# A change to a kernel

A Trainium2 kernel in Tile for eight cores. Each change is traced through the code before it is run; then its result is given, and at the end why.

## The inputs

From the reference program:

~~~python
D_MODEL = 1024
BATCH = 1
SEQ = 1024
DEPTH = 1
HEAD_DIM = 64
ATTN_HEADS = 8
ATTN_WIDTH = ATTN_HEADS * HEAD_DIM
ROPE_DIM = HEAD_DIM // 4
ROPE_THETA = 500000.0
DILATED_PATTERNS = ((128, 1), (512, 4), (2048, 16))
HG_HEADS = 4
HG_EXPAND = 128
HG_VDIM = 128
HG_KDIM = HG_HEADS * HG_EXPAND
HG_WIDTH = HG_HEADS * HG_VDIM
HG_CHUNK = 64
MIX_WIDTH = ATTN_WIDTH + HG_WIDTH
IN_SIZES = (ATTN_WIDTH, ATTN_WIDTH, ATTN_WIDTH, HG_KDIM, HG_KDIM, HG_WIDTH, HG_WIDTH)
IN_COLS = sum(IN_SIZES)
D_FF = 2816
EPS = 1e-6
NEG_INF = -1e30
kernel_name = 'hymba_longnet_hgrn2_macaron_block'
_drawn_inputs = setup_float32
def setup_float32(seed: int = 0) -> dict:
    key = jax.random.key(0)
    ks = jax.random.split(key, 20)
    f32 = jnp.float32
    def nrm(k, shape, fan_in):
        return jax.random.normal(k, shape, f32) * (fan_in ** -0.5)
    def gain(k, shape):
        return 1.0 + 0.02 * jax.random.normal(k, shape, f32)
    return {
        'x': jax.random.normal(ks[0], (BATCH, SEQ, D_MODEL), f32),
        'ffn1_norm': gain(ks[1], (DEPTH, D_MODEL)),
        'ffn1_w1': nrm(ks[2], (DEPTH, D_MODEL, D_FF), D_MODEL),
        'ffn1_w3': nrm(ks[3], (DEPTH, D_MODEL, D_FF), D_MODEL),
        'ffn1_w2': nrm(ks[4], (DEPTH, D_FF, D_MODEL), D_FF),
        'mix_norm': gain(ks[5], (DEPTH, D_MODEL)),
        'w_in': nrm(ks[6], (DEPTH, D_MODEL, IN_COLS), D_MODEL),
        'q_norm': gain(ks[7], (DEPTH, HEAD_DIM)),
        'k_norm': gain(ks[8], (DEPTH, HEAD_DIM)),
        'hg_lb_logits': 0.1 * jax.random.normal(ks[9], (DEPTH + 1, HG_KDIM), f32),
        'hg_out_norm': gain(ks[10], (DEPTH, HG_VDIM)),
        'w_out': nrm(ks[11], (DEPTH, MIX_WIDTH, D_MODEL), MIX_WIDTH),
        'ffn2_norm': gain(ks[12], (DEPTH, D_MODEL)),
        'ffn2_w1': nrm(ks[13], (DEPTH, D_MODEL, D_FF), D_MODEL),
        'ffn2_w3': nrm(ks[14], (DEPTH, D_MODEL, D_FF), D_MODEL),
        'ffn2_w2': nrm(ks[15], (DEPTH, D_FF, D_MODEL), D_FF),
    }
def setup_float32(seed=0):
    import zlib
    import numpy as np
    out = dict(_drawn_inputs(seed))
    spreads = {}
    factors = {'ffn1_norm': 5.018,
     'mix_norm': 3.17,
     'q_norm': 8.0,
     'k_norm': 8.0,
     'hg_out_norm': 6.46,
     'ffn2_norm': 7.812}
    for name, (base, spread) in spreads.items():
        noise = np.random.default_rng([zlib.crc32(name.encode()), seed]).standard_normal(out[name].shape)
        drawn = base * np.exp(spread * noise) if base else spread * noise
        out[name] = __import__('jax').numpy.asarray(drawn.astype(out[name].dtype))
    for name, factor in factors.items():
        out[name] = (out[name] * factor).astype(out[name].dtype)
    return out
def setup_inputs():
    return {k: jnp.asarray(v).astype(jnp.bfloat16) for k, v in setup_float32(0).items()}
~~~

## The kernel

This version passes the check below.

~~~python
import math
import ml_dtypes
import numpy as np
import concourse.bass as bass
import concourse.tile as tile
from concourse import mybir
from concourse.libnrt import PhysicalAddress, get_dma_mask_from_physical
from concourse.replica_groups import logical_to_physical_core_id
BF = mybir.dt.bfloat16
F32 = mybir.dt.float32
ALU = mybir.AluOpType
ACTF = mybir.ActivationFunctionType
GROUP = [list(range(8))]
EPS = 1e-6
S = 1024
D = 1024
FL = 1408
NJ = FL // 128
def input_shard_spec():
    return {
        "ffn1_w1": (None, None, "hbm"),
        "ffn1_w3": (None, None, "hbm"),
        "ffn1_w2": (None, "hbm", None),
        "ffn2_w1": (None, None, "hbm"),
        "ffn2_w3": (None, None, "hbm"),
        "ffn2_w2": (None, "hbm", None),
    }
def _constants():
    bf = ml_dtypes.bfloat16
    c = {}
    blk = np.kron(np.eye(2), np.ones((64, 64)))
    rot = np.zeros((128, 128), np.float32)
    for b in (0, 64):
        for i in range(8):
            rot[b + i + 8, b + i] = -1.0
            rot[b + i, b + i + 8] = 1.0
    s_, t_ = np.meshgrid(np.arange(128), np.arange(128), indexing="ij")
    mask = (s_ // 64 == t_ // 64) & (s_ <= t_)
    c["pack"] = np.concatenate([blk, rot, mask], axis=1).astype(bf)
    inv = np.float32(500000.0) ** (-np.arange(0, 16, 2, dtype=np.float32) / np.float32(16))
    ang = np.arange(S, dtype=np.float32)[None, :] * inv[:, None].astype(np.float32)
    c["rope"] = np.concatenate([np.concatenate([f(ang)] * 2) for f in (np.cos, np.sin)], axis=1).astype(np.float32)
    d = np.arange(128)[:, None] - (np.arange(S)[None, :] - 896)
    cnt = (
        ((d >= 0) & (d <= 128)).astype(np.float64)
        + ((d >= 0) & (d <= 512) & (d % 4 == 0))
        + ((d >= 0) & (d % 16 == 0))
    )
    c["logc"] = np.where(cnt > 0, np.log(np.maximum(cnt, 1)), -1e30).astype(np.float32)
    return c
def kernel(tc, ins, outs):
    nc = tc.nc
    out = outs[0]
    con = {k: nc.inline_tensor(v, name="c_" + k) for k, v in _constants().items()}
    with tc.sbuf_pool(name="sb", bufs=1) as sb, tc.sbuf_pool(name="wk", bufs=1) as wk, \
            tc.psum_pool(name="ps", bufs=1) as pp:
        with tc.manual_schedule(engines={mybir.EngineType.SP, mybir.EngineType.Pool}):
            _body(tc, nc, ins, out, con, sb, wk, pp)
def _body(tc, nc, ins, out, con, sb, wk, pp):
    mm, act, dve, pool = nc.tensor.matmul, nc.scalar.activation, nc.vector, nc.gpsimd
    cnt = [0]
    def nm(s):
        cnt[0] += 1
        return f"{s}{cnt[0]}"
    BANKS = {"bk": 3, "n": 2, "mx": 3}
    def psum(shape, tag, dt=F32):
        return pp.tile(shape, dt, name=nm(tag), tag=tag, bufs=BANKS[tag])
    def tmp(shape, dt, tag, bufs=1):
        return wk.tile(shape, dt, name=nm(tag), tag=tag, bufs=bufs)
    w_in = ins["w_in"]
    pid = nc.sync.partition_id()
    par = (pid // 2) * 2 + 1 - pid % 2
    head = pid // 2
    recvY = [sb.tile([128, 512], BF, name=f"recvY{c}") for c in range(2)]
    hA = [wk.tile([128, 8, 512], BF, name=f"hA{c}", tag=f"hA{c}", bufs=1) for c in range(2)]
    mr = [sb.tile([128, 8, 64], BF, name=f"mr{c}") for c in range(2)]
    h2 = [sb.tile([128, 2, 8, 64], BF, name=f"h2{c}") for c in range(2)]
    recvZ = [sb.tile([64, 1024], BF, name=f"recvZ{c}") for c in range(2)]
    PIECES = (((0, 512), (512, 512)), ((0, 512), (512, 256), (768, 256)))
    oAll = [[nc.dram_tensor(f"oAll{c}{o}", [8, 64, w], BF) for o, w in PIECES[c]] for c in range(2)]
    shared = [t[:] for t in recvY + hA + mr] + [t[:, 1] for t in h2] + [t[:] for t in recvZ]
    shared += [o[:, :, :] for c in range(2) for o in oAll[c]]
    nwr = sb.tile([32, 128], BF, name="nwr")
    ident = sb.tile([128, 128], BF, name="ident")
    pack = sb.tile([128, 3, 128], BF, name="pack")
    blk, rotT, mask = (pack[:, i] for i in range(3))
    rope = sb.tile([128, 2, S], F32, name="rope")
    cos, sin = rope[:, 0], rope[:, 1]
    logc = sb.tile([128, S], F32, name="logc")
    onesb = sb.tile([128, 128], BF, name="onesb")
    ones = sb.tile([128, 128], BF, name="ones")
    eps = sb.tile([128, 1], F32, name="eps")
    one1 = sb.tile([128, 1], F32, name="one1")
    nwa = sb.tile([8, 128], BF, name="nwa")
    nc.scalar.dma_start(out=nwa[:], in_=ins["ffn1_norm"][0].rearrange("(k p) -> k p", p=128))
    xo = tmp([128, 2, D], BF, "k4", 2)
    x3 = ins["x"][0].rearrange("(c r) d -> c r d", c=2)
    apid = nc.scalar.partition_id()
    apar = (apid // 2) * 2 + 1 - apid % 2
    nc.sync.dma_start(out=xo[:, 0], in_=x3[:, bass.ds(pid * 64, 64), :])
    nc.scalar.dma_start(out=xo[:, 1], in_=x3[:, bass.ds(apar * 64, 64), :])
    nc.scalar.preload_act_table_set("natural_log_exp_and_others")
    pool.memset(ident[:], 0.0)
    pool.affine_select(out=ident[:], in_=ident[:], compare_op=ALU.not_equal, fill=1.0, base=0,
                       pattern=[[-1, 128]], channel_multiplier=1)
    dve.memset(nwr[:], 0.0)
    dve.memset(ones[:], 1.0)
    dve.memset(onesb[:], 1.0)
    dve.memset(onesb[0:64], 0.0)
    dve.memset(eps[:], EPS)
    dve.memset(one1[:], 1.0)
    ahead = apid // 2
    nc.scalar.dma_start(out=nwr[25:27, :], in_=ins["hg_lb_logits"][:, bass.ds(ahead * 128, 128)])
    for i, n in ((1, "mix_norm"), (2, "ffn2_norm")):
        pool.dma_start(out=nwr[i * 8:(i + 1) * 8, :], in_=ins[n][0].rearrange("(k p) -> k p", p=128))
    pool.dma_start(out=nwr[24:25, 0:64], in_=ins["q_norm"][0:1, :])
    pool.dma_start(out=nwr[24:25, 64:128], in_=ins["k_norm"][0:1, :])
    pool.dma_start(out=nwr[27:28, :], in_=ins["hg_out_norm"][0:1, :])
    pool.dma_start(out=nwr[28:29, 0:64], in_=ins["hg_out_norm"][0:1, 64:128])
    pool.dma_start(out=nwr[28:29, 64:128], in_=ins["hg_out_norm"][0:1, 0:64])
    qT = sb.tile([128, S], BF, name="qT")
    kT = sb.tile([128, S], BF, name="kT")
    va = sb.tile([128, 8, 64], BF, name="va")
    ibd = sb.tile([128, 8, 2, 64], BF, name="ibd")
    itk = sb.tile([128, 8, 64], BF, name="itk")
    stf = [sb.tile([128, 9, 64], F32, name="stf0")] * 2
    pool.memset(ibd[:], 0.0)
    pool.memset(stf[0][:, 0], 0.0)
    pool.memset(rope[:, 0], 1.0)
    pool.memset(rope[:, 1], 0.0)
    ident2 = sb.tile([128, 128], BF, name="ident2")
    CB = ((0, 256), (256, 384), (640, 384), (1024, 384))
    FW = {1: {}, 2: {}}
    def load_up(n, bi):
        o, w = CB[bi]
        for nmw in ("w1", "w3"):
            t = wk.tile([128, 8, w], BF, name=nm(nmw), tag=f"{nmw}b{bi}", bufs=1)
            nc.sync.dma_start(
                out=t[:], in_=ins[f"ffn{n}_{nmw}"][0, :, o:o + w].rearrange("(k p) f -> p k f", p=128))
            for jj in range(w // 128):
                FW[n][nmw, o // 128 + jj] = t[:, :, jj * 128:(jj + 1) * 128]
    def load_down(n):
        w2 = wk.tile([128, NJ, D], BF, name=nm("w2"), tag="w2", bufs=1)
        for d0 in (0, 512):
            nc.sync.dma_start(
                out=w2[:, :, d0:d0 + 512],
                in_=ins[f"ffn{n}_w2"][0, :, d0:d0 + 512].rearrange("(j p) d -> p j d", p=128))
        FW[n]["w2"] = w2
    for bi in range(4):
        load_up(1, bi)
    load_down(1)
    def col_slice(t, lo, base, n):
        nc.sync.dma_start(out=t[:, :, lo:lo + n],
                          in_=w_in[0, :, bass.ds(base, n)].rearrange("(k p) f -> p k f", p=128))
    wqk = sb.tile([128, 8, 128], BF, name="wqk")
    whf = sb.tile([128, 8, 128], BF, name="whf")
    whq = sb.tile([128, 8, 128], BF, name="whq")
    wvi = sb.tile([128, 8, 128], BF, name="wvi")
    tick = sb.tile([1, 8], BF, name="tick")
    col_slice(wqk, 0, pid * 64, 64)
    col_slice(wqk, 64, pid * 64 + 512, 64)
    col_slice(whf, 0, head * 128 + 2048, 128)
    def after(i, ap):
        nc.sync.dma_start(out=tick[:, i:i + 1], in_=ap)
    nw = sb.tile([128, 32], F32, name="nw")
    na = sb.tile([128, 8], F32, name="na")
    xT = sb.tile([128, 8, 128], BF, name="xT")
    xw = tmp([128, 8, 256], BF, "xw")
    sq1 = tmp([128, 8, 256], BF, "k4", 2)
    hx = tmp([128, 8, 256], BF, "hx")
    nap = psum([128, 8], "n", BF)
    nc.tensor.transpose(nap[:], nwa[:], ident[0:8, 0:8])
    dve.tensor_copy(na[:], nap[:])
    for g in range(4):
        tp = psum([128, 2, 256], "bk", BF)
        for kk in range(2):
            for o in range(2):
                k = g * 2 + kk
                nc.tensor.transpose(tp[:, kk, o * 128:(o + 1) * 128], xo[:, o, k * 128:(k + 1) * 128], ident[:])
        for kk in range(2):
            k = g * 2 + kk
            dve.tensor_scalar(xw[:, k], tp[:, kk], na[:, k:k + 1], None, ALU.mult)
        act(sq1[:, g * 2:g * 2 + 2], tp[:], ACTF.Square)
        act(xT[:, g * 2:g * 2 + 2], tp[:, :, 0:128], ACTF.Copy)
    def rstd_from(ss, shape, n, rtag="nf"):
        r = tmp(shape, F32, rtag, 7 if rtag == "f512" else 3)
        act(r[:], ss, ACTF.Ln, scale=1.0 / n, bias=eps[0:shape[0]])
        act(r[:], r[:], ACTF.Exp, scale=-0.5)
        return r
    ssp = psum([128, 256], "n")
    for k in range(8):
        mm(ssp[:], ones[:], sq1[:, k], start=(k == 0), stop=(k == 7))
    r1 = rstd_from(ssp[:], [128, 256], D)
    for g in range(4):
        gs = slice(g * 2, g * 2 + 2)
        dve.tensor_tensor(hx[:, gs], xw[:, gs], r1[:].unsqueeze(1).to_broadcast([128, 2, 256]), ALU.mult)
    def swiglu(h1, h3, dst, shape):
        xc = tmp(shape, F32, "sg", 4)
        e = tmp(shape, F32, "sg", 4)
        dve.tensor_scalar(xc[:], h1, -40.0, None, ALU.max)
        act(e[:], xc[:], ACTF.Exp, scale=-1.0)
        act(e[:], e[:], ACTF.Ln, bias=one1[:])
        act(e[:], e[:], ACTF.Exp, scale=-1.0)
        dve.tensor_tensor(xc[:], xc[:], e[:], ALU.mult)
        dve.tensor_tensor(dst, xc[:], h3, ALU.mult)
    with tc.collective(replica_groups=GROUP, shared_outs=shared, sems=20) as cc:
        sems = list(cc.sems)
        def pair_send(dst, src):
            s_ = sems.pop()
            n = 0
            for arm in tc.SwitchCoreId([mybir.EngineType.Pool], n=128):
                pa = PhysicalAddress.from_phys(logical_to_physical_core_id(arm.logical ^ 1, arm.node_id_4))
                m = get_dma_mask_from_physical(arm.pa.phys, pa.phys)
                n = max(n, bin(m).count("1"))
                cc.remote_dma(dst, src, remote_sem=s_, pid=pa.pnc, routing_id=pa.rid, dma_engine_mask=m)
            cc.wait_inc(s_, n, acquire=[dst])
        def bcast(dst, src, repeat=None, rearrange=None):
            s_ = sems.pop()
            kw = {"repeat": repeat} if repeat else {"rearrange": rearrange}
            inc = cc.remote_dma_broadcast_einops(dst, src, remote_sem=s_, **kw)
            cc.wait_inc(s_, inc, acquire=[dst])
        a1 = tmp([128, NJ, 256], BF, "a")
        a1v = a1[:].rearrange("p j (o c t) -> p j c o t", o=2, c=2)
        xTv = xT[:].rearrange("p k (c t) -> p c k t", c=2)
        hxv = hx[:].rearrange("p k (o c t) -> p k c o t", o=2, c=2)
        def up1(j):
            src = xw if j < 2 else hx
            ph = psum([128, 2, 256], "bk")
            for i, w in enumerate(("w1", "w3")):
                for k in range(8):
                    mm(ph[:, i], FW[1][w, j][:, k], src[:, k], start=(k == 0), stop=(k == 7))
            if j < 2:
                hr = tmp([128, 2, 256], F32, "nf", 3)
                dve.tensor_tensor(hr[:], ph[:], r1[:].unsqueeze(1).to_broadcast([128, 2, 256]), ALU.mult)
                ph = hr
            swiglu(ph[:, 0], ph[:, 1], a1[:, j], [128, 256])
        def up_chunk(n, j0, j1, rhs, dst):
            nj = j1 - j0
            ph = psum([128, nj, 2, 2, 64], "bk")
            for jj in range(nj):
                for i, w in enumerate(("w1", "w3")):
                    for k in range(8):
                        mm(ph[:, jj, i], FW[n][w, j0 + jj][:, k], rhs(k), start=(k == 0), stop=(k == 7))
            swiglu(ph[:, :, 0], ph[:, :, 1], dst, [128, nj, 2, 64])
        for j in range(2):
            up1(j)
        nwp = psum([128, 32], "n", BF)
        nc.tensor.transpose(nwp[:], nwr[:], ident[0:32, 0:32])
        dve.tensor_copy(nw[:], nwp[:])
        qkw = sb.tile([128, 1], F32, name="qkw")
        dve.tensor_scalar(qkw[0:64], nw[0:64, 24:25], 0.125, None, ALU.mult)
        dve.tensor_copy(qkw[64:128], nw[64:128, 24:25])
        lbd = sb.tile([128, 4], F32, name="lbd")
        dve.tensor_tensor(lbd[:, 0:1], nw[:, 26:27], nw[:, 25:26], ALU.subtract)
        dve.tensor_scalar(lbd[:, 0:1], lbd[:, 0:1], 40.0, -40.0, ALU.min, ALU.max)
        act(lbd[:, 1:2], lbd[:, 0:1], ACTF.Exp, scale=-1.0)
        act(lbd[:, 1:2], lbd[:, 1:2], ACTF.Ln, bias=one1[:])
        dve.tensor_tensor(lbd[:, 2:3], lbd[:, 0:1], lbd[:, 1:2], ALU.add)
        lb = sb.tile([128, 1], F32, name="lb")
        lnk = sb.tile([128, 1], F32, name="lnk")
        act(lb[:], lbd[:, 2:3], ACTF.Exp, scale=-1.0)
        dve.tensor_scalar(lnk[:], lbd[:, 1:2], -1.0, None, ALU.mult)
        dve.tensor_scalar(ident2[:], ident[:], 2.0, None, ALU.mult)
        for j in range(2, 8):
            up1(j)
        JA = ((8, 10), (10, 11))
        def up1c(c):
            for j0, j1 in JA:
                up_chunk(1, j0, j1, lambda k: hxv[:, k, c], a1v[:, j0:j1, c])
        x1 = [sb.tile([128, 8, 64], F32, name=f"x1{c}") for c in range(2)]
        ysend = [tmp([128, 8, 64], BF, "b512", 7) for c in range(2)]
        def w2_part(c):
            ys = []
            for g in range(2):
                y = psum([128, 4, 2, 64], "bk")
                for d in range(4):
                    for j in range(NJ):
                        mm(y[:, d], FW[1]["w2"][:, j, (g * 4 + d) * 128:(g * 4 + d + 1) * 128], a1v[:, j, c],
                           start=(j == 0), stop=(j == NJ - 1))
                gs = slice(g * 4, g * 4 + 4)
                act(ysend[c][:, gs], y[:, :, 1], ACTF.Copy)
                dve.scalar_tensor_tensor(x1[c][:, gs], y[:, :, 0], 0.5, xTv[:, c, gs], ALU.mult, ALU.add)
            pair_send(recvY[c][:], ysend[c][:].rearrange("p k t -> p (k t)"))
        def norm_own(src, dst, wcol):
            xw_ = tmp([128, 8, 64], F32, "nf", 3)
            sq = tmp([128, 8, 64], BF, "nb", 4)
            act(sq[:], src, ACTF.Square)
            dve.tensor_tensor(xw_[:], src, nw[:, wcol:wcol + 8].unsqueeze(2).to_broadcast([128, 8, 64]), ALU.mult)
            ss = psum([128, 64], "n")
            for k in range(8):
                mm(ss[:], ones[:], sq[:, k], start=(k == 0), stop=(k == 7))
            r = rstd_from(ss[:], [128, 64], D)
            dve.tensor_tensor(dst, xw_[:], r[:].unsqueeze(1).to_broadcast([128, 8, 64]), ALU.mult)
        hS = [sb.tile([128, 8, 64], BF, name=f"hS{c}") for c in range(2)]
        def mixnorm(c):
            dve.scalar_tensor_tensor(x1[c][:], recvY[c][:].rearrange("p (k t) -> p k t", k=8), 0.5, x1[c][:],
                                     ALU.mult, ALU.add)
            norm_own(x1[c][:], hS[c][:], 8)
            bcast(hA[c][:], hS[c][:].rearrange("p k t -> p (k t)"), repeat="R p f -> S p R f")
        up1c(0)
        w2_part(0)
        after(0, recvY[0][0:1, 0:1])
        col_slice(whq, 0, head * 128 + 1536, 128)
        col_slice(wvi, 0, pid * 64 + 1024, 64)
        col_slice(wvi, 64, pid * 64 + 2560, 64)
        nc.sync.dma_start(out=pack[:], in_=con["pack"].rearrange("p (i m) -> p i m", i=3))
        for b in (0, 64):
            nc.sync.dma_start(out=rope[b:b + 16], in_=con["rope"].rearrange("p (i m) -> p i m", i=2))
        wg = [None, None]
        mixnorm(0)
        up1c(1)
        w2_part(1)
        after(1, recvY[1][0:1, 0:1])
        for i, w in enumerate(("w1", "w3")):
            wg[i] = wk.tile([128, 8, 256], BF, name=f"wg{i}", tag=f"{w}b0", bufs=1)
            nc.sync.dma_start(out=wg[i][:], in_=w_in[0, :, 3072 + 256 * i:3328 + 256 * i].rearrange(
                "(k p) f -> p k f", p=128))
        nc.sync.dma_start(out=logc[:], in_=con["logc"][:, :])
        mixnorm(1)
        after(2, hA[1][0:1, 0, 0:1])
        wo = wk.tile([128, 8, D], BF, name="wo", tag="w2", bufs=1)
        for q in range(2):
            nc.sync.dma_start(out=wo[q * 64:q * 64 + 64],
                              in_=ins["w_out"][0, q * 512:q * 512 + 512, :].rearrange("(r p) d -> p r d", p=64))
        load_up(2, 0)
        gate = [sb.tile([128, 4, 2, 64], BF, name=f"gate{c}") for c in range(2)]
        H = slice(64, 128)
        def gate_part(c):
            pg = psum([128, 4, 64], "n")
            for h in range(4):
                for k in range(8):
                    mm(pg[:, h], wg[h // 2][:, k, (h % 2) * 128:(h % 2 + 1) * 128], hS[c][:, k], start=(k == 0), stop=(k == 7))
            xc = tmp([128, 4, 2, 64], F32, "nf", 3)
            e = tmp([128, 4, 2, 64], F32, "nf", 3)
            for s in range(2):
                dve.tensor_scalar(xc[H, :, s], pg[s * 64:(s + 1) * 64], -40.0, None, ALU.max)
            act(e[H], xc[H], ACTF.Exp, scale=-1.0)
            act(e[H], e[H], ACTF.Ln, bias=one1[H])
            act(e[H], e[H], ACTF.Exp, scale=-1.0)
            for s in range(2):
                hc = nw[H, 28 - s:29 - s]
                dve.scalar_tensor_tensor(gate[c][H, :, s], xc[H, :, s], hc, e[H, :, s], ALU.mult, ALU.mult)
        ms = [sb.tile([128, 8, 64], BF, name=f"ms{c}") for c in range(2)]
        def proj(c, w):
            p = psum([128, 512], "bk")
            hv = hA[c][:].rearrange("p r (k t) -> p k r t", k=8)
            for k in range(8):
                mm(p[:], w[:, k], hv[:, k], start=(k == 0), stop=(k == 7))
            return p
        def qk_post(c, p):
            cs = slice(c * 512, (c + 1) * 512)
            qw = tmp([128, 512], BF, "b512", 7)
            qsq = tmp([128, 512], BF, "b512", 7)
            act(qw[:], p[:], ACTF.Copy, scale=qkw[:])
            act(qsq[:], p[:], ACTF.Square)
            pss = psum([128, 512], "mx")
            mm(pss[:], blk, qsq[:], start=True, stop=True)
            prt = psum([128, 512], "mx")
            mm(prt[:], rotT, qw[:], start=True, stop=True)
            rs = rstd_from(pss[:], [128, 512], 64, "f512")
            t1 = tmp([128, 512], F32, "f512", 7)
            t2 = tmp([128, 512], F32, "f512", 7)
            dve.scalar_tensor_tensor(t1[:], p[:], qkw[:], cos[:, cs], ALU.mult, ALU.mult)
            dve.tensor_tensor(t2[:], prt[:], sin[:, cs], ALU.mult)
            dve.tensor_tensor(t1[:], t1[:], t2[:], ALU.add)
            dve.tensor_tensor(t1[:], t1[:], rs[:], ALU.mult)
            dve.tensor_copy(qT[0:64, cs], t1[0:64])
            dve.tensor_tensor(qT[64:128, cs], t1[0:64], qT[0:64, cs], ALU.subtract)
            dve.tensor_copy(kT[64:128, cs], t1[64:128])
            act(kT[0:64, cs], t1[64:128], ACTF.Copy)
        def vi_post(c, p):
            vi = tmp([128, 512], BF, "b512", 7)
            act(vi[:], p[:], ACTF.Copy)
            tp = psum([128, 4, 128], "mx", BF)
            for i in range(4):
                nc.tensor.transpose(tp[:, i], vi[:, i * 128:(i + 1) * 128], ident[:])
            ks = slice(c * 4, c * 4 + 4)
            dve.tensor_copy(va[:, ks], tp[:, :, 0:64])
            dve.tensor_copy(itk[:, ks], tp[:, :, 64:128])
            act(ibd[0:64, ks, 0], tp[0:64, :, 64:128], ACTF.Copy)
            act(ibd[64:128, ks, 1], tp[64:128, :, 64:128], ACTF.Copy)
        def hg_elem(c, pf, pq):
            xc = tmp([128, 512], F32, "f512", 7)
            l1 = tmp([128, 512], F32, "f512", 7)
            l2 = tmp([128, 512], F32, "f512", 7)
            G = tmp([128, 512], F32, "f512", 7)
            dve.tensor_scalar(xc[:], pf[:], -40.0, None, ALU.max)
            act(l2[:], xc[:], ACTF.Exp, scale=-1.0)
            act(l1[:], l2[:], ACTF.Ln, bias=one1[:])
            act(l2[:], l2[:], ACTF.Ln, scale=lb[:], bias=one1[:])
            for i in range(8):
                s_ = slice(i * 64, (i + 1) * 64)
                dve.tensor_tensor_scan(G[:, s_], l2[:, s_], l1[:, s_], 0.0, ALU.add, ALU.subtract)
            dec = tmp([128, 8], F32, "hdec", 2)
            Gv = G[:].rearrange("p (c t) -> p c t", t=64)
            act(dec[:], Gv[:, :, 63], ACTF.Exp)
            dve.tensor_tensor(l1[:], l1[:], xc[:], ALU.add)
            dve.tensor_tensor(l1[:], l1[:], G[:], ALU.add)
            kin = tmp([128, 512], BF, "b512", 7)
            act(kin[:], l1[:], ACTF.Exp, scale=-1.0, bias=lnk[:])
            act(l2[:], G[:], ACTF.Exp)
            qd = tmp([128, 512], BF, "b512", 7)
            dve.tensor_tensor(qd[:], pq[:], l2[:], ALU.mult)
            kdec = tmp([128, 8, 64], BF, "b512", 7)
            dve.tensor_tensor(kdec[:], kin[:].rearrange("p (c t) -> p c t", t=64),
                              dec[:].unsqueeze(2).to_broadcast([128, 8, 64]), ALU.mult)
            return qd, kin, kdec, dec
        def hg_core(c, qd, kin, kdec, dec):
            pa = psum([128, 4, 128], "mx")
            for i in range(4):
                mm(pa[:, i], kin[:, i * 128:(i + 1) * 128], qd[:, i * 128:(i + 1) * 128], start=True, stop=True)
            am = tmp([128, 4, 128], BF, "b512", 7)
            dve.tensor_tensor(am[:], pa[:], mask.unsqueeze(1).to_broadcast([128, 4, 128]), ALU.mult)
            pk = psum([128, 4, 128], "mx", BF)
            for i in range(4):
                nc.tensor.transpose(pk[:, i], kdec[:, 2 * i:2 * i + 2].rearrange("p c t -> p (c t)"), ident[:])
            kd = tmp([128, 4, 128], BF, "b512", 7)
            act(kd[:], pk[:], ACTF.Copy)
            pst = psum([128, 4, 2, 64], "mx")
            for i in range(4):
                mm(pst[:, i], kd[:, i], ibd[:, c * 4 + i], start=True, stop=True)
            if c:
                dve.tensor_copy(stf[c][:, 0], stf[0][:, 8])
            for n in range(8):
                dve.scalar_tensor_tensor(stf[c][:, n + 1], stf[c][:, n], dec[:, n:n + 1],
                                         pst[:, n // 2, n % 2], ALU.mult, ALU.add)
            pv = tmp([128, 8, 64], BF, "b512", 7)
            dve.tensor_copy(pv[:], stf[c][:, 0:8])
            po = psum([64, 512], "mx")
            with tc.manual_schedule(engines={mybir.EngineType.PE}):
                for i in range(4):
                    mm(po[:, i * 128:(i + 1) * 128], itk[:, c * 4 + i], am[:, i], start=True, stop=False,
                       skip_group_check=True)
                    for n in (2 * i, 2 * i + 1):
                        t = slice(n * 64, n * 64 + 64)
                        mm(po[:, t], pv[:, n], qd[:, t], start=False, stop=True, skip_group_check=True)
            dve.tensor_copy(ms[c][64:128], po[:].rearrange("p (s t) -> p s t", t=64))
        def attn(c, i):
            qt = c * 4 + i
            nk = (qt + 1) * 128
            T = tmp([128, 1024], F32, "k4", 2)
            m = tmp([128, 2], F32, "am", 2)
            lo = 896 - 128 * qt
            for h, n0 in enumerate(range(0, nk, 512)):
                n1 = min(nk, n0 + 512)
                pS = psum([128, 512], "mx")
                mm(pS[:, :n1 - n0], qT[:, qt * 128:(qt + 1) * 128], kT[:, n0:n1], start=True, stop=True)
                dve.tensor_tensor_reduce(T[:, n0:n1], pS[:, :n1 - n0], logc[:, lo + n0:lo + n1], 1.0,
                                         m[:, 0:1] if h else -1e30, ALU.add, ALU.max, accum_out=m[:, h:h + 1])
            m = m[:, 1:2] if nk > 512 else m[:, 0:1]
            dve.tensor_scalar(m, m, -1.0, None, ALU.mult)
            P = tmp([128, 1024], BF, "aP", 2)
            den = tmp([128, 1], F32, "ad", 2)
            act(P[:, :nk], T[:, :nk], ACTF.Exp, bias=m, accum_out=den[:])
            dve.reciprocal(den[:], den[:])
            dg = tmp([128, 128], BF, "adg", 2)
            dve.tensor_scalar(dg[:], ident[:], den[:], None, ALU.mult)
            PT = tmp([128, 8, 128], BF, "aPT", 2)
            for k0 in range(0, qt + 1, 4):
                k1 = min(qt + 1, k0 + 4)
                pt = psum([128, 4, 128], "mx")
                for k in range(k0, k1):
                    mm(pt[:, k - k0], P[:, k * 128:(k + 1) * 128], dg[:], start=True, stop=True)
                dve.tensor_copy(PT[:, k0:k1], pt[:, :k1 - k0])
            po = psum([64, 2, 64], "mx")
            for k in range(qt + 1):
                mm(po[:].rearrange("p s t -> p (s t)"), va[:, k], PT[:, k], start=(k == 0), stop=(k == qt))
            act(ms[c][0:64, 2 * i:2 * i + 2], po[:], ACTF.Copy)
        x2 = x1
        x2bt = tmp([128, 2, 8, 128], BF, "hx")
        x2b = [x2bt[:, c] for c in range(2)]
        for c in range(2):
            pool.memset(x2b[c][:, :, 64:128], 0.0)
        def a2a(c):
            bcast(mr[c][:], ms[c][:], rearrange="R p S f -> S p R f")
        def owner(c):
            rec = mr[c][H].rearrange("p (h s) t -> p h s t", s=2)
            rsq = tmp([128, 4, 2, 64], BF, "nb", 4)
            act(rsq[:], mr[c][:].rearrange("p (h s) t -> p h s t", s=2), ACTF.Square)
            dve.tensor_tensor(rec, rec, gate[c][H], ALU.mult)
            ss = psum([128, 4, 64], "n")
            for s in range(2):
                mm(ss[:], onesb[:], rsq[:, :, s], start=(s == 0), stop=(s == 1))
            rr = rstd_from(ss[:], [128, 4, 64], 128)
            mx = tmp([128, 8, 64], BF, "nb", 4)
            act(mx[0:64], mr[c][0:64], ACTF.Copy)
            dve.tensor_tensor(mx[H].rearrange("p (h s) t -> p h s t", s=2), rec,
                              rr[H].unsqueeze(2).to_broadcast([64, 4, 2, 64]), ALU.mult)
            xw2 = tmp([128, 8, 64], F32, "nf", 3)
            sq = tmp([128, 8, 64], BF, "nb", 4)
            for g in range(2):
                gs = slice(g * 4, g * 4 + 4)
                po = psum([128, 4, 64], "n")
                for d in range(4):
                    for r in range(8):
                        mm(po[:, d], wo[:, r, (g * 4 + d) * 128:(g * 4 + d + 1) * 128], mx[:, r],
                           start=(r == 0), stop=(r == 7))
                dve.tensor_tensor(x2[c][:, gs], po[:], x1[c][:, gs], ALU.add)
                act(sq[:, gs], x2[c][:, gs], ACTF.Square)
                dve.tensor_tensor(xw2[:, gs], x2[c][:, gs],
                                  nw[:, 16 + g * 4:20 + g * 4].unsqueeze(2).to_broadcast([128, 4, 64]), ALU.mult)
            ss = psum([128, 64], "n")
            for k in range(8):
                mm(ss[:], ones[:], sq[:, k], start=(k == 0), stop=(k == 7))
            r = rstd_from(ss[:], [128, 64], D)
            dve.tensor_tensor(h2[c][:, 0], xw2[:], r[:].unsqueeze(1).to_broadcast([128, 8, 64]), ALU.mult)
            pair_send(h2[c][:, 1], h2[c][:, 0])
            pool.tensor_copy(x2b[c][:, :, 0:64], x2[c][:])
        a2t = tmp([128, 2, NJ, 2, 64], BF, "a")
        a2 = [a2t[:, c] for c in range(2)]
        def up2(c):
            for j0 in range(0, NJ, 2):
                j1 = min(NJ, j0 + 2)
                up_chunk(2, j0, j1, lambda k: h2[c][:, :, k], a2[c][:, j0:j1])
        def down2(c, pi):
            o, w = PIECES[c][pi]
            pz = psum([128, w], "bk")
            for d in range(w // 128):
                mm(pz[:, d * 128:(d + 1) * 128], x2b[c][:, o // 128 + d], ident2[:], start=(d == 0), stop=True,
                   skip_group_check=True)
            for j in range(NJ):
                mm(pz[:], a2[c][:, j].rearrange("p o t -> p (o t)"), FW[2]["w2"][:, j, o:o + w],
                   start=False, stop=(j == NJ - 1), skip_group_check=True)
            zs = tmp([128, w], BF, "ob", 3)
            act(zs[64:128], pz[64:128], ACTF.Copy, scale=0.5)
            rz = recvZ[c][:, o:o + w]
            pair_send(rz, zs[64:128])
            ob = tmp([64, w], BF, "ob", 3)
            dve.scalar_tensor_tensor(ob[:], pz[0:64], 0.5, rz, ALU.mult, ALU.add)
            dst = oAll[c][pi]
            bcast(dst[:, :, :], ob[:], repeat="R p f -> S R p f")
            nc.sync.dma_start(
                out=out[0, c * 512:(c + 1) * 512, o:o + w].rearrange("(r p) d -> r p d", p=64), in_=dst[:, :, :])
        def mix(c):
            pqk = proj(c, wqk)
            qk_post(c, pqk)
            pf = proj(c, whf)
            pq = proj(c, whq)
            hg = hg_elem(c, pf, pq)
            pvi = proj(c, wvi)
            vi_post(c, pvi)
            hg_core(c, *hg)
            for i in range(4):
                attn(c, i)
            a2a(c)
        gate_part(0)
        gate_part(1)
        mix(0)
        after(3, mr[0][0:1, 0, 0:1])
        load_up(2, 1)
        load_up(2, 2)
        owner(0)
        after(4, h2[0][0:1, 1, 0, 0:1])
        load_up(2, 3)
        mix(1)
        owner(1)
        load_down(2)
        up2(0)
        up2(1)
        for c in range(2):
            for pi in range(len(PIECES[c])):
                down2(c, pi)
~~~

## The check

Each version is built for the chip and then run in the instruction-level simulator with its race detector on. The run must end, and the outputs must be finite and agree with the reference within bounds. A version can fail by a data race, a semaphore race, a deadlock, NaN or inf, wrong values, a read of memory that it has not written, or a refusal by the build. The simulator fills memory that was never written with NaN and refuses most reads of bytes that still belong to an earlier tile. Tile gives a tile its slot at its first write; tiles of one tag take their slots in the order in which the code first writes them, while other ready work may be reordered; a deadlock over slots is found when the kernel is built. The race detector takes semaphore waits and drains, with what follows from them, as order. Queue order serves between TensorE's matmuls and transposes, except in the row-tile case below; on another engine it does not order a compute instruction's write after an earlier compute instruction's read, whatever the distance. It also counts as data races, when nothing orders them, two engines on one PSUM bank and 32-partition quadrant, reads included; two matmuls from different row tiles of one tiling mode into one bank and quadrant; and two Pool instructions in which different Q7 cores both read or both write the same 16 partitions, the cores being counted from each operand's start partition. A wait on an engine's compute instruction covers its earlier compute instructions. Most reads of SBUF or PSUM bytes last written under another tensor's name are refused, padding included.

## Change 1, to the kernel above

~~~diff
--- before.py
+++ after.py
@@ -54,7 +54,7 @@
     con = {k: nc.inline_tensor(v, name="c_" + k) for k, v in _constants().items()}
     with tc.sbuf_pool(name="sb", bufs=1) as sb, tc.sbuf_pool(name="wk", bufs=1) as wk, \
             tc.psum_pool(name="ps", bufs=1) as pp:
-        with tc.manual_schedule(engines={mybir.EngineType.SP, mybir.EngineType.Pool}):
+        with tc.manual_schedule():
             _body(tc, nc, ins, out, con, sb, wk, pp)
 def _body(tc, nc, ins, out, con, sb, wk, pp):
     mm, act, dve, pool = nc.tensor.matmul, nc.scalar.activation, nc.vector, nc.gpsimd
@@ -62,7 +62,7 @@
     def nm(s):
         cnt[0] += 1
         return f"{s}{cnt[0]}"
-    BANKS = {"bk": 3, "n": 2, "mx": 3}
+    BANKS = {"bk": 3, "n": 1, "mx": 4}
     def psum(shape, tag, dt=F32):
         return pp.tile(shape, dt, name=nm(tag), tag=tag, bufs=BANKS[tag])
     def tmp(shape, dt, tag, bufs=1):
@@ -316,13 +316,6 @@
             nc.sync.dma_start(out=wg[i][:], in_=w_in[0, :, 3072 + 256 * i:3328 + 256 * i].rearrange(
                 "(k p) f -> p k f", p=128))
         nc.sync.dma_start(out=logc[:], in_=con["logc"][:, :])
-        mixnorm(1)
-        after(2, hA[1][0:1, 0, 0:1])
-        wo = wk.tile([128, 8, D], BF, name="wo", tag="w2", bufs=1)
-        for q in range(2):
-            nc.sync.dma_start(out=wo[q * 64:q * 64 + 64],
-                              in_=ins["w_out"][0, q * 512:q * 512 + 512, :].rearrange("(r p) d -> p r d", p=64))
-        load_up(2, 0)
         gate = [sb.tile([128, 4, 2, 64], BF, name=f"gate{c}") for c in range(2)]
         H = slice(64, 128)
         def gate_part(c):
@@ -347,30 +340,40 @@
             for k in range(8):
                 mm(p[:], w[:, k], hv[:, k], start=(k == 0), stop=(k == 7))
             return p
-        def qk_post(c, p):
+        st = [{}, {}]
+        def qk_a(c):
+            d = st[c]
             cs = slice(c * 512, (c + 1) * 512)
-            qw = tmp([128, 512], BF, "b512", 7)
-            qsq = tmp([128, 512], BF, "b512", 7)
-            act(qw[:], p[:], ACTF.Copy, scale=qkw[:])
-            act(qsq[:], p[:], ACTF.Square)
+            p = proj(c, wqk)
+            d["qw"] = tmp([128, 512], BF, "b512", 7)
+            d["qsq"] = tmp([128, 512], BF, "b512", 7)
+            act(d["qw"][:], p[:], ACTF.Copy, scale=qkw[:])
+            act(d["qsq"][:], p[:], ACTF.Square)
+            d["t1"] = tmp([128, 512], F32, "f512", 7)
+            dve.scalar_tensor_tensor(d["t1"][:], p[:], qkw[:], cos[:, cs], ALU.mult, ALU.mult)
+        def qk_b(c):
+            d = st[c]
+            cs = slice(c * 512, (c + 1) * 512)
             pss = psum([128, 512], "mx")
-            mm(pss[:], blk, qsq[:], start=True, stop=True)
+            mm(pss[:], blk, d["qsq"][:], start=True, stop=True)
             prt = psum([128, 512], "mx")
-            mm(prt[:], rotT, qw[:], start=True, stop=True)
+            mm(prt[:], rotT, d["qw"][:], start=True, stop=True)
             rs = rstd_from(pss[:], [128, 512], 64, "f512")
-            t1 = tmp([128, 512], F32, "f512", 7)
+            t1 = d["t1"]
             t2 = tmp([128, 512], F32, "f512", 7)
-            dve.scalar_tensor_tensor(t1[:], p[:], qkw[:], cos[:, cs], ALU.mult, ALU.mult)
             dve.tensor_tensor(t2[:], prt[:], sin[:, cs], ALU.mult)
             dve.tensor_tensor(t1[:], t1[:], t2[:], ALU.add)
             dve.tensor_tensor(t1[:], t1[:], rs[:], ALU.mult)
+            act(kT[0:64, cs], t1[64:128], ACTF.Copy)
             dve.tensor_copy(qT[0:64, cs], t1[0:64])
+            dve.tensor_copy(kT[64:128, cs], t1[64:128])
             dve.tensor_tensor(qT[64:128, cs], t1[0:64], qT[0:64, cs], ALU.subtract)
-            dve.tensor_copy(kT[64:128, cs], t1[64:128])
-            act(kT[0:64, cs], t1[64:128], ACTF.Copy)
-        def vi_post(c, p):
-            vi = tmp([128, 512], BF, "b512", 7)
+        def vi_a(c):
+            p = proj(c, wvi)
+            vi = st[c]["vi"] = tmp([128, 512], BF, "b512", 7)
             act(vi[:], p[:], ACTF.Copy)
+        def vi_b(c):
+            vi = st[c]["vi"]
             tp = psum([128, 4, 128], "mx", BF)
             for i in range(4):
                 nc.tensor.transpose(tp[:, i], vi[:, i * 128:(i + 1) * 128], ident[:])
@@ -379,63 +382,80 @@
             dve.tensor_copy(itk[:, ks], tp[:, :, 64:128])
             act(ibd[0:64, ks, 0], tp[0:64, :, 64:128], ACTF.Copy)
             act(ibd[64:128, ks, 1], tp[64:128, :, 64:128], ACTF.Copy)
-        def hg_elem(c, pf, pq):
+        def hf_a(c):
+            d = st[c]
+            pf = proj(c, whf)
             xc = tmp([128, 512], F32, "f512", 7)
-            l1 = tmp([128, 512], F32, "f512", 7)
-            l2 = tmp([128, 512], F32, "f512", 7)
-            G = tmp([128, 512], F32, "f512", 7)
+            l1 = d["l1"] = tmp([128, 512], F32, "f512", 7)
+            l2 = d["l2"] = tmp([128, 512], F32, "f512", 7)
             dve.tensor_scalar(xc[:], pf[:], -40.0, None, ALU.max)
             act(l2[:], xc[:], ACTF.Exp, scale=-1.0)
             act(l1[:], l2[:], ACTF.Ln, bias=one1[:])
             act(l2[:], l2[:], ACTF.Ln, scale=lb[:], bias=one1[:])
+            pool.tensor_tensor(xc[:], l1[:], xc[:], ALU.add)
+            d["lx"] = xc
+        def hq_a(c):
+            d = st[c]
+            pq = proj(c, whq)
+            d["hq"] = tmp([128, 512], F32, "f512", 7)
+            act(d["hq"][:], pq[:], ACTF.Copy)
+        def hf_b(c):
+            d = st[c]
+            l1, l2, lx = d["l1"], d["l2"], d["lx"]
+            G = tmp([128, 512], F32, "f512", 7)
             for i in range(8):
                 s_ = slice(i * 64, (i + 1) * 64)
                 dve.tensor_tensor_scan(G[:, s_], l2[:, s_], l1[:, s_], 0.0, ALU.add, ALU.subtract)
-            dec = tmp([128, 8], F32, "hdec", 2)
+            dec = d["dec"] = tmp([128, 8], F32, "hdec", 2)
             Gv = G[:].rearrange("p (c t) -> p c t", t=64)
+            act(l2[:], G[:], ACTF.Exp)
             act(dec[:], Gv[:, :, 63], ACTF.Exp)
-            dve.tensor_tensor(l1[:], l1[:], xc[:], ALU.add)
-            dve.tensor_tensor(l1[:], l1[:], G[:], ALU.add)
-            kin = tmp([128, 512], BF, "b512", 7)
-            act(kin[:], l1[:], ACTF.Exp, scale=-1.0, bias=lnk[:])
-            act(l2[:], G[:], ACTF.Exp)
-            qd = tmp([128, 512], BF, "b512", 7)
-            dve.tensor_tensor(qd[:], pq[:], l2[:], ALU.mult)
-            kdec = tmp([128, 8, 64], BF, "b512", 7)
+            dve.tensor_tensor(lx[:], lx[:], G[:], ALU.add)
+            kin = d["kin"] = tmp([128, 512], BF, "b512", 7)
+            act(kin[:], lx[:], ACTF.Exp, scale=-1.0, bias=lnk[:])
+            qd = d["qd"] = tmp([128, 512], BF, "b512", 7)
+            dve.tensor_tensor(qd[:], d["hq"][:], l2[:], ALU.mult)
+            kdec = d["kdec"] = tmp([128, 8, 64], BF, "b512", 7)
             dve.tensor_tensor(kdec[:], kin[:].rearrange("p (c t) -> p c t", t=64),
                               dec[:].unsqueeze(2).to_broadcast([128, 8, 64]), ALU.mult)
-            return qd, kin, kdec, dec
-        def hg_core(c, qd, kin, kdec, dec):
+        def core1(c):
+            d = st[c]
+            kin, qd, kdec = d["kin"], d["qd"], d["kdec"]
             pa = psum([128, 4, 128], "mx")
             for i in range(4):
                 mm(pa[:, i], kin[:, i * 128:(i + 1) * 128], qd[:, i * 128:(i + 1) * 128], start=True, stop=True)
-            am = tmp([128, 4, 128], BF, "b512", 7)
+            am = d["am"] = tmp([128, 4, 128], BF, "b512", 7)
             dve.tensor_tensor(am[:], pa[:], mask.unsqueeze(1).to_broadcast([128, 4, 128]), ALU.mult)
             pk = psum([128, 4, 128], "mx", BF)
             for i in range(4):
                 nc.tensor.transpose(pk[:, i], kdec[:, 2 * i:2 * i + 2].rearrange("p c t -> p (c t)"), ident[:])
-            kd = tmp([128, 4, 128], BF, "b512", 7)
+            kd = d["kd"] = tmp([128, 4, 128], BF, "b512", 7)
             act(kd[:], pk[:], ACTF.Copy)
+        def core2(c):
+            d = st[c]
+            dec = d["dec"]
             pst = psum([128, 4, 2, 64], "mx")
             for i in range(4):
-                mm(pst[:, i], kd[:, i], ibd[:, c * 4 + i], start=True, stop=True)
+                mm(pst[:, i], d["kd"][:, i], ibd[:, c * 4 + i], start=True, stop=True)
             if c:
                 dve.tensor_copy(stf[c][:, 0], stf[0][:, 8])
             for n in range(8):
                 dve.scalar_tensor_tensor(stf[c][:, n + 1], stf[c][:, n], dec[:, n:n + 1],
                                          pst[:, n // 2, n % 2], ALU.mult, ALU.add)
-            pv = tmp([128, 8, 64], BF, "b512", 7)
-            dve.tensor_copy(pv[:], stf[c][:, 0:8])
+            pv = d["pv"] = tmp([128, 8, 64], BF, "b512", 7)
+            act(pv[:], stf[c][:, 0:8], ACTF.Copy)
+        def core3(c):
+            d = st[c]
+            qd, pv = d["qd"], d["pv"]
             po = psum([64, 512], "mx")
-            with tc.manual_schedule(engines={mybir.EngineType.PE}):
-                for i in range(4):
-                    mm(po[:, i * 128:(i + 1) * 128], itk[:, c * 4 + i], am[:, i], start=True, stop=False,
-                       skip_group_check=True)
-                    for n in (2 * i, 2 * i + 1):
-                        t = slice(n * 64, n * 64 + 64)
-                        mm(po[:, t], pv[:, n], qd[:, t], start=False, stop=True, skip_group_check=True)
+            for i in range(4):
+                mm(po[:, i * 128:(i + 1) * 128], itk[:, c * 4 + i], d["am"][:, i], start=True, stop=False,
+                   skip_group_check=True)
+                for n in (2 * i, 2 * i + 1):
+                    t = slice(n * 64, n * 64 + 64)
+                    mm(po[:, t], pv[:, n], qd[:, t], start=False, stop=True, skip_group_check=True)
             dve.tensor_copy(ms[c][64:128], po[:].rearrange("p (s t) -> p s t", t=64))
-        def attn(c, i):
+        def att_s(c, i):
             qt = c * 4 + i
             nk = (qt + 1) * 128
             T = tmp([128, 1024], F32, "k4", 2)
@@ -452,16 +472,29 @@
             P = tmp([128, 1024], BF, "aP", 2)
             den = tmp([128, 1], F32, "ad", 2)
             act(P[:, :nk], T[:, :nk], ACTF.Exp, bias=m, accum_out=den[:])
+            st[c]["P", i] = P, den
+        def att_d(c, i):
+            P, den = st[c]["P", i]
             dve.reciprocal(den[:], den[:])
-            dg = tmp([128, 128], BF, "adg", 2)
+            dg = st[c]["dg", i] = tmp([128, 128], BF, "adg", 2)
             dve.tensor_scalar(dg[:], ident[:], den[:], None, ALU.mult)
-            PT = tmp([128, 8, 128], BF, "aPT", 2)
+        def att_t(c, i):
+            qt = c * 4 + i
+            P, den = st[c]["P", i]
+            dg = st[c]["dg", i]
+            PT = st[c]["PT", i] = tmp([128, 8, 128], BF, "aPT", 2)
             for k0 in range(0, qt + 1, 4):
                 k1 = min(qt + 1, k0 + 4)
                 pt = psum([128, 4, 128], "mx")
                 for k in range(k0, k1):
                     mm(pt[:, k - k0], P[:, k * 128:(k + 1) * 128], dg[:], start=True, stop=True)
-                dve.tensor_copy(PT[:, k0:k1], pt[:, :k1 - k0])
+                if k0:
+                    act(PT[:, k0:k1], pt[:, :k1 - k0], ACTF.Copy)
+                else:
+                    dve.tensor_copy(PT[:, k0:k1], pt[:, :k1 - k0])
+        def att_v(c, i):
+            qt = c * 4 + i
+            PT = st[c]["PT", i]
             po = psum([64, 2, 64], "mx")
             for k in range(qt + 1):
                 mm(po[:].rearrange("p s t -> p (s t)"), va[:, k], PT[:, k], start=(k == 0), stop=(k == qt))
@@ -473,24 +506,28 @@
             pool.memset(x2b[c][:, :, 64:128], 0.0)
         def a2a(c):
             bcast(mr[c][:], ms[c][:], rearrange="R p S f -> S p R f")
-        def owner(c):
+        def own_a(c):
+            d = st[c]
             rec = mr[c][H].rearrange("p (h s) t -> p h s t", s=2)
             rsq = tmp([128, 4, 2, 64], BF, "nb", 4)
             act(rsq[:], mr[c][:].rearrange("p (h s) t -> p h s t", s=2), ACTF.Square)
-            dve.tensor_tensor(rec, rec, gate[c][H], ALU.mult)
+            mg = tmp([128, 4, 2, 64], F32, "nf", 3)
+            dve.tensor_tensor(mg[H], rec, gate[c][H], ALU.mult)
             ss = psum([128, 4, 64], "n")
             for s in range(2):
                 mm(ss[:], onesb[:], rsq[:, :, s], start=(s == 0), stop=(s == 1))
             rr = rstd_from(ss[:], [128, 4, 64], 128)
-            mx = tmp([128, 8, 64], BF, "nb", 4)
+            mx = d["mx"] = tmp([128, 8, 64], BF, "nb", 4)
             act(mx[0:64], mr[c][0:64], ACTF.Copy)
-            dve.tensor_tensor(mx[H].rearrange("p (h s) t -> p h s t", s=2), rec,
+            dve.tensor_tensor(mx[H].rearrange("p (h s) t -> p h s t", s=2), mg[H],
                               rr[H].unsqueeze(2).to_broadcast([64, 4, 2, 64]), ALU.mult)
+        def own_b(c):
+            mx = st[c]["mx"]
             xw2 = tmp([128, 8, 64], F32, "nf", 3)
             sq = tmp([128, 8, 64], BF, "nb", 4)
             for g in range(2):
                 gs = slice(g * 4, g * 4 + 4)
-                po = psum([128, 4, 64], "n")
+                po = psum([128, 4, 64], "mx")
                 for d in range(4):
                     for r in range(8):
                         mm(po[:, d], wo[:, r, (g * 4 + d) * 128:(g * 4 + d + 1) * 128], mx[:, r],
@@ -499,6 +536,9 @@
                 act(sq[:, gs], x2[c][:, gs], ACTF.Square)
                 dve.tensor_tensor(xw2[:, gs], x2[c][:, gs],
                                   nw[:, 16 + g * 4:20 + g * 4].unsqueeze(2).to_broadcast([128, 4, 64]), ALU.mult)
+            st[c]["own"] = xw2, sq
+        def own_c(c):
+            xw2, sq = st[c]["own"]
             ss = psum([128, 64], "n")
             for k in range(8):
                 mm(ss[:], ones[:], sq[:, k], start=(k == 0), stop=(k == 7))
@@ -508,10 +548,9 @@
             pool.tensor_copy(x2b[c][:, :, 0:64], x2[c][:])
         a2t = tmp([128, 2, NJ, 2, 64], BF, "a")
         a2 = [a2t[:, c] for c in range(2)]
-        def up2(c):
-            for j0 in range(0, NJ, 2):
-                j1 = min(NJ, j0 + 2)
-                up_chunk(2, j0, j1, lambda k: h2[c][:, :, k], a2[c][:, j0:j1])
+        def up2(c, u):
+            j0, j1 = 2 * u, min(NJ, 2 * u + 2)
+            up_chunk(2, j0, j1, lambda k: h2[c][:, :, k], a2[c][:, j0:j1])
         def down2(c, pi):
             o, w = PIECES[c][pi]
             pz = psum([128, w], "bk")
@@ -525,38 +564,102 @@
             act(zs[64:128], pz[64:128], ACTF.Copy, scale=0.5)
             rz = recvZ[c][:, o:o + w]
             pair_send(rz, zs[64:128])
+            st[c]["pz", pi] = pz, rz
+        def down2_fin(c, pi):
+            o, w = PIECES[c][pi]
+            pz, rz = st[c]["pz", pi]
             ob = tmp([64, w], BF, "ob", 3)
             dve.scalar_tensor_tensor(ob[:], pz[0:64], 0.5, rz, ALU.mult, ALU.add)
             dst = oAll[c][pi]
             bcast(dst[:, :, :], ob[:], repeat="R p f -> S R p f")
             nc.sync.dma_start(
                 out=out[0, c * 512:(c + 1) * 512, o:o + w].rearrange("(r p) d -> r p d", p=64), in_=dst[:, :, :])
-        def mix(c):
-            pqk = proj(c, wqk)
-            qk_post(c, pqk)
-            pf = proj(c, whf)
-            pq = proj(c, whq)
-            hg = hg_elem(c, pf, pq)
-            pvi = proj(c, wvi)
-            vi_post(c, pvi)
-            hg_core(c, *hg)
-            for i in range(4):
-                attn(c, i)
-            a2a(c)
         gate_part(0)
+        qk_a(0)
+        mixnorm(1)
+        hf_a(0)
+        qk_b(0)
+        hq_a(0)
         gate_part(1)
-        mix(0)
+        hf_b(0)
+        vi_a(0)
+        after(2, hA[1][0:1, 0, 0:1])
+        wo = wk.tile([128, 8, D], BF, name="wo", tag="w2", bufs=1)
+        for q in range(2):
+            nc.sync.dma_start(out=wo[q * 64:q * 64 + 64],
+                              in_=ins["w_out"][0, q * 512:q * 512 + 512, :].rearrange("(r p) d -> p r d", p=64))
+        load_up(2, 0)
+        att_s(0, 0)
+        att_s(0, 1)
+        qk_a(1)
+        vi_b(0)
+        core1(0)
+        att_d(0, 0)
+        hf_a(1)
+        att_t(0, 0)
+        core2(0)
+        qk_b(1)
+        att_d(0, 1)
+        att_t(0, 1)
+        att_s(0, 2)
+        hq_a(1)
+        att_v(0, 0)
+        att_v(0, 1)
+        att_s(0, 3)
+        att_d(0, 2)
+        core3(0)
+        vi_a(1)
+        att_t(0, 2)
+        att_d(0, 3)
+        att_t(0, 3)
+        att_v(0, 2)
+        att_v(0, 3)
+        a2a(0)
         after(3, mr[0][0:1, 0, 0:1])
         load_up(2, 1)
         load_up(2, 2)
-        owner(0)
+        hf_b(1)
+        att_s(1, 0)
+        vi_b(1)
+        core1(1)
+        att_d(1, 0)
+        att_t(1, 0)
+        own_a(0)
+        core2(1)
+        att_s(1, 1)
+        own_b(0)
+        att_v(1, 0)
+        att_d(1, 1)
+        att_t(1, 1)
+        core3(1)
+        own_c(0)
         after(4, h2[0][0:1, 1, 0, 0:1])
         load_up(2, 3)
-        mix(1)
-        owner(1)
+        att_s(1, 2)
+        att_v(1, 1)
+        att_d(1, 2)
+        att_t(1, 2)
+        att_s(1, 3)
+        up2(0, 0)
+        att_v(1, 2)
+        att_d(1, 3)
+        att_t(1, 3)
+        up2(0, 1)
+        att_v(1, 3)
+        a2a(1)
+        up2(0, 2)
+        own_a(1)
+        up2(0, 3)
+        own_b(1)
         load_down(2)
-        up2(0)
-        up2(1)
-        for c in range(2):
-            for pi in range(len(PIECES[c])):
-                down2(c, pi)
+        up2(0, 4)
+        own_c(1)
+        up2(0, 5)
+        for u in range(6):
+            up2(1, u)
+        todo = [(c, pi) for c in range(2) for pi in range(len(PIECES[c]))]
+        for n, (c, pi) in enumerate(todo):
+            down2(c, pi)
+            if n:
+                down2_fin(*todo[n - 1])
+        down2_fin(*todo[-1])
~~~

### Trace

1. Hunks in order.
   - `manual_schedule` loses its engine set, so every engine follows code order.
   - `BANKS`: `n` 2 to 1, `mx` 3 to 4.
   - `mixnorm(1)`, `after(2,…)`, the `wo` loads and `load_up(2, 0)` move later.
   - `qk_post`, `vi_post`, `hg_elem`, `hg_core` and `attn` are split into parts passing tiles through `st` (tags `b512`, `f512`, `hdec`, `aP`, `ad`, `adg`, `aPT`).
   - `l1 + xc` moves to Pool, `pq` gets an fp32 copy `hq`, the `pv` copy and late `PT` copies go to ACT, and the inner PE manual block goes.
   - `owner` splits in three, with new `mg` (`nf`) and its `po` in `mx`.
   - `up2` is cut by `u`; `down2` is split, so `pz` outlives the next send.
   - The driver is a long interleaving.

2. PSUM banks. 3 + 1 + 4 = 8, which is all there are. The largest tiles are [128, 512] fp32 and [128, 2, 256] fp32, 2 KiB each.

3. Can one `n` bank block? Its users are `nap`, `ssp`, `nwp`, `ss` in `norm_own`, `pg`, and `ss` in `own_a` and `own_c`. Each is read out inside its own function before the next one is written: `pg` by two `tensor_scalar` calls, each `ss` by the Ln in `rstd_from`. At most one is live. In `own_b`, `po` no longer asks for `n`.

4. `mx` and `bk`. `pss`, `prt`, `tp`, `pa`, `pk`, `pst`, both `po`, `pS` and `pt` are all read out in the function that writes them, two live at most. For `bk`, `down2(n)` runs before `down2_fin(n-1)`: two `pz` live of three, and no other `bk` tile falls between.

5. `f512`, 7 slots. `qk_a(0)` t1; `hf_a(0)` xc, l1, l2; `qk_b(0)` rs, t2; `hq_a(0)` hq: seven. `hf_b(0)` G is the eighth, but t1, rs and t2 ended in `qk_b(0)`. Then t1, xc, l1, l2, rs, t2, hq of half 1 are tiles 9 to 15; all of half 0 ended at `hf_b(0)`. G of half 1 is the sixteenth, and t1 of half 1 ended in `qk_b(1)`. No stall that cannot clear.

6. `b512`, 7 slots. ysend0, ysend1, qw0, qsq0, kin0, qd0, kdec0 are tiles 1 to 7; vi0 is 8, qw1 9, qsq1 10, am0 11, kd0 12, pv0 13. Does pv0 find a slot? `core2(0)` precedes `qk_b(1)` and `core3(0)`, so qd0, am0, kd0, qw1 and qsq1 are live: five. kin0 ended in the `pa` matmuls, kdec0 in the `pk` transposes and vi0 in `vi_b(0)`. Free slots exist. A strict ring would put tile 13 in qd0's slot, which `core3(0)` still reads, and would deadlock; slots are taken from a free pool at first write, so a live tile is not picked. Half 1 (vi1, kin1, qd1, kdec1, am1, kd1, pv1) never exceeds seven live.

7. Attention tags, two slots each.
   - P00 and P01 are written, then read in `att_t(0, 0)` and `att_t(0, 1)`; `att_s(0, 2)` comes after both.
   - dg00 ends in `att_t(0, 0)`, dg01 in `att_t(0, 1)`, before `att_d(0, 2)`.
   - PT00 and PT01 end at `att_v(0, 0)` and `att_v(0, 1)`, ahead of `att_t(0, 2)`.
   - den01 ends at `att_d(0, 1)`, ahead of `att_s(0, 2)`.
   - In half 1, PT for i = 2 follows `att_v(1, 0)` and `att_v(1, 1)`; for i = 3 it follows `att_v(1, 2)`. At most two live throughout.

8. `nf` (3), `nb` (4), `ob` (3). `own_a` uses mg and rr and finishes both; xw2 lives from `own_b` to `own_c`, joined only by r. rsq, mx, sq make three in `nb`. For `ob`: zs0, zs1, ob0, then zs2 needs zs0's send done; that send is earlier on Pool and needs nothing later.

9. Is each value written before its first read?
   - `att_s(0, 0)` reads qT and kT columns from `qk_b(0)`, earlier.
   - `att_v(0, 0)` reads `va[:, 0]` from `vi_b(0)`, earlier.
   - `att_v(1, 0)` with qt = 4 reads `va[:, 0..4]`, after `vi_b(1)`.
   - `core2(0)` reads ibd after `vi_b(0)`.
   - `qk_a(1)` needs hA[1], sent in `mixnorm(1)`, earlier; `gate_part(1)` needs hS[1], likewise.
   - `own_a(0)` follows `a2a(0)`; `up2(0, 0)` follows `own_c(0)` and `load_up(2, 0)`.
   - `a2a(1)` follows `core3(1)` and `att_v(1, 3)`, so ms[1] is full.

10. Arithmetic of the gate path. `pool.tensor_tensor(xc[:], l1[:], xc[:], ALU.add)` leaves l1 intact, so the scan still subtracts the right values. Then lx gets G added and `kin` is exp(-(l1 + xc + G) + lnk), as before. `act(l2[:], G[:], ACTF.Exp)` overwrites l2 after the eight scans read it. qd is hq times that. The same numbers.

11. The new Pool instruction. All operands are SBUF, 128 partitions from 0, fp32. The Trainium skill's GPSIMD reference says core k owns partitions 16k to 16k+15, and every other Pool compute operand also starts at 0, so no core crosses. xc was last read by the Exp on ACT and written by DVE, dependencies tracked under its own name. Pool reaches it behind the wait of `mixnorm(1)`'s broadcast, which depends only on earlier work of the peers.

12. Accumulation in `core3`. With start on `po[:, i*128:…]`, the PSUM page says the bits of the whole bank are cleared in the written quadrants. Does a later start spoil an open sum? The order is start i, then its two pv matmuls, then start i+1; group i is finished by then. The removed inner block only fixed PE order, which the outer one now fixes. `own_b`'s groups also run one after another in their bank, and `down2` clears only at d == 0.

13. stf is shared by both halves. It is now read by ACT for pv0; `core2(1)` writes `stf[:, 0]` and columns 1 to 8 much later, and the ACT read is a tracked access, so DVE waits for it.

14. Operand legality. `mg[H]`, `rec`, `gate[c][H]` and `rr[H]` all start at partition 64, one quadrant. ACT reads of PSUM `pq` and `pt` into SBUF are allowed. `mg` and `e` are read only on H, which is written.

15. Weight slots and SP order. `load_up(2, 0)` takes w1b0/w3b0 from wg, last read in `gate_part(1)`, which now precedes it. wo follows `w2_part(1)`; `load_down(2)` follows `own_b(1)`, wo's last reader. x2bt takes `hx` after `up1c(1)`. The a2 tile takes `a` after `w2_part(1)`. SP's `after(2…4)` each wait on an earlier send.

16. Semaphores. 2 + 2 + 2 + 2 + 5 + 5 = 18 of 20, each popped once and in the same order on every core. In the pipelined `down2`, piece n's send and wait precede piece n-1's broadcast on all cores alike, so no cycle forms. Buffers in `shared` are each received once.

17. Weighing. No race or stale read turned up. The riskiest access is the first write of pv0 while qd0 is live; it closes because kin0, kdec0 and vi0 are released by `core1(0)` and `vi_b(0)`. Forecast: the version should pass, with a slot deadlock as the remaining risk.

Verdict before the run: it passes the check (chance of passing: 82 in 100).

### Result

The version passed the check.

## Why change 1 passed

A near version failed with a data race:

~~~text
concourse.bass_interp.WorkerRaceCondition: Worker process crashed during simulation: 2 (exit code 1), 3 (exit code 1), 4 (exit code 1), 5 (exit code 1), 6 (exit code 1), 7 (exit code 1), 8 (exit code 1)
Worker 2 raised bass_rust.RaceCondition: Multi-core race on hA1_110: prior op issued by core 0, current op issued by core 0 (detected on core 1)
WRITE(hA1_110) without proper synchronization with prior op WRITE(hA1_110) that updates collective_16_88 to 4, but this WRITE only waited on collective_16_88 >= 0.
[cut]
~~~

From that version to this one:

~~~diff
--- before.py
+++ after.py
@@ -317,5 +317,4 @@
                 "(k p) f -> p k f", p=128))
         nc.sync.dma_start(out=logc[:], in_=con["logc"][:, :])
-        mixnorm(1)
         gate = [sb.tile([128, 4, 2, 64], BF, name=f"gate{c}") for c in range(2)]
         H = slice(64, 128)
~~~

The move of `mixnorm(1)` is where it could most easily break. The function ends in `bcast(hA[c][:], …, repeat="R p f -> S p R f")`, a push in which each core writes into every core's `hA[1]`. The passing version deletes the early call before `gate` and keeps one, between `qk_a(0)` and `hf_a(0)`, so each core pushes into `hA[1]` once.

The near version differs only by that extra `mixnorm(1)`. It pushes into `hA[1]` twice, each time with a newly popped semaphore. The message reports just this shape: `WRITE(hA1_110)` against a prior `WRITE(hA1_110)`, both issued by core 0 and detected on core 1, the later having waited only for `>= 0`. Only this broadcast writes `hA[1]`, so the pair is core 0's two pushes into core 1. The deciding rule is that `cc.wait_inc` counts arrivals on this core, so core 0's wait cannot order its second remote write after the first has landed on core 1. No line sends word back.

A second call would also add half of `recvY[1]` into `x1[1]` again; that consequence was not run to an output.

The other risks close too: one `n` tile is live at a time, at most two `pz` occupy `bk`, and `pv` finds a free `b512` slot.

On a chip. No chip run of this version is shown, and a pass in the simulator leaves that open.

The trace in hindsight. Step 16 decided it: "Buffers in `shared` are each received once" is the property the near version lost for `hA[1]`. Taken literally it is false of `recvZ`: `recvZ[0]` receives two sends and `recvZ[1]` three, in disjoint columns, so it is each part that is received once. The semaphore count holds: nine pair sends and nine broadcasts make 18 of 20 slots.

Step 11 is false in "Pool reaches it behind the wait of `mixnorm(1)`'s broadcast": that `wait_inc` executes nothing and does not hold Pool; the add depends on the tracked `l1` and `xc`. Step 16 is false in "piece n's send and wait precede piece n-1's broadcast": no Pool wait stands there; the count holds the DVE read of `rz` in `down2_fin`.

The result settles the doubt over a slot deadlock at pv0. The recounts of `f512` (16 tiles) and `b512` (pv0 as the thirteenth) agree. Step 6 counts one live tile too many at pv0: the last readers of kd0 are the `pst` matmuls earlier in `core2(0)`, so four are live, not five. Step 4's "both `po`" misses a third one in `mx`, that of `own_b`, which is also read out in its own function.

To carry over. When a call that pushes into peers' buffers is moved, check that the old call is gone and that each sender pushes into each part of a receive buffer once, unless the sender learns that the earlier push has landed and that the peer's reads of it are done. A local `wait_inc` that counts only the arrivals of that same push on this core does not tell the sender that.
